# A change to a kernel

A Trainium2 kernel in raw Bass. Each change is traced through the code before it is run; then its result is given, and at the end why.

## The inputs

From the reference program:

~~~python
D_MODEL = 1024
BATCH = 1
SEQ = 256
DEPTH = 2
N_HEADS = 16
HEAD_DIM = D_MODEL // N_HEADS
D_FF = ((8 * D_MODEL // 3 + 127) // 128) * 128
CONV_WIDTH = 3
Q_BLOCK = 128
N_MIXERS = 2
N_MOD = 6
RMS_EPS = 1e-6
N_SB_LAYERS = (DEPTH + 1) // 2
N_FOX_LAYERS = DEPTH // 2
GRID_W = 64
CTX_LEN = 256
N_MIXERS_2 = 4
NORM_EPS = 1e-6
ROPE_THETA = 10000.0
HEAD_DIM_2 = 64
BLOCK = 128
NEG_INF = -1e30
DIFF_HEADS = D_MODEL // (2 * HEAD_DIM_2)
DIFF_V_DIM = 2 * HEAD_DIM_2
DIFF_QK_WIDTH = 2 * DIFF_HEADS * HEAD_DIM_2
DIFF_V_WIDTH = DIFF_HEADS * DIFF_V_DIM
SHORT_CONV_W = 3
WIN_Q_HEADS = D_MODEL // HEAD_DIM_2
WIN_KV_HEADS = 4
WIN_GROUP = WIN_Q_HEADS // WIN_KV_HEADS
WINDOW = 128
SPAN = BLOCK + 2 * WINDOW
CONF_CONV_W = 31
D_FF_2 = -(-(8 * D_MODEL) // (3 * 256)) * 256
_drawn_inputs = setup_inputs
def setup_inputs(seed=0):
    out = dict(first_inputs(seed))
    for name, value in second_inputs(seed + 1).items():
        if name != "x":
            out[name + "_2"] = value
    return out
def setup_inputs(seed=0):
    import zlib
    import numpy as np
    out = dict(_drawn_inputs(seed))
    spreads = {}
    factors = {'g_ffn_post': 2.685,
     'b_conv': 6.979,
     'norm2_2': 3.083,
     'diff_q_norm_2': 8.0,
     'diff_k_norm_2': 8.0,
     'diff_lam_q1_2': 64.0,
     'diff_lam_k1_2': 64.0,
     'diff_lam_q2_2': 8.0,
     'diff_lam_k2_2': 8.0,
     'diff_subln_2': 5.291}
    for name, (base, spread) in spreads.items():
        noise = np.random.default_rng([zlib.crc32(name.encode()), seed]).standard_normal(out[name].shape)
        drawn = base * np.exp(spread * noise) if base else spread * noise
        out[name] = jnp.asarray(drawn.astype(out[name].dtype))
    for name, factor in factors.items():
        out[name] = (out[name] * factor).astype(out[name].dtype)
    return out
~~~

## The kernel

This version passes the check below. Parts that the changes do not touch are left out, as marked.

~~~python
import numpy as np
from contextlib import ExitStack
import concourse.bass as bass
from concourse import mybir
D, S, FF, H, P = 1024, 256, 2816, 16, 128
KT, FT = D // P, FF // P
EPS = 1e-6
NRAW, NSPL = 4, 6
LAYERS = 4
LAM_INIT = 0.8 - 0.6 * float(np.exp(-0.3 * 0))
NEG = -1e30
SM = {}
def _layout():
    at = 0
    for name, n in [(f"g{l}{k}", 8) for l in range(4) for k in "af"] + \
            [(f"gp{l}{k}", 8) for l in range(2) for k in "af"] + \
            [(f"b{l}{p}", 8) for l in range(4) for p in range(6)] + \
            [(f"wc{l}{k}", FT) for l in range(2) for k in range(3)] + [(f"bc{l}", FT) for l in range(2)] + \
# ... lines 19 to 24 left out
HALF = {}
# ... lines 26 to 28 left out
        HALF[key] = len(HALF)
def _order():
    start = {}
    for l in range(LAYERS):
# ... lines 33 to 45 left out
        elif l == 2:
            for g in range(6):
                half, kind = g // 3, g % 3
                for q in range(2):
                    _chunk("qkv2", 4 * kind + 2 * half + q, ("d", g, q, 0), ("d", g, q, 1))
# ... lines 51 to 54 left out
        for i in range(4):
            _chunk(f"wo{l}", i, ("wo", l, 2 * i), ("wo", l, 2 * i + 1))
# ... lines 57 to 60 left out
        for i in range(11):
            _chunk(f"down{l}", i, ("down", l, 2 * i), ("down", l, 2 * i + 1))
# ... lines 63 to 66 left out
CHUNK_OF = {n: (c, n - halves[0]) for c, (_, _, halves) in enumerate(CHUNKS) for n in halves}
# ... lines 68 to 86 left out
def _spread(groups, places, first=0, end=None):
    steps = [(l, p, j) for l, p in groups for j in range(8)][first:end]
    for i, step in enumerate(steps):
        MODS_AT.setdefault(places[i * len(places) // len(steps)], []).append(step)
def _plan():
    def heads(l, first, last):
        return [("head", l, s) for s in range(first, last)]
    def halves(first, last):
        return [("lo", n) for n in range(first, last)]
    _spread([(0, 2), (0, 3)], [("head", 0, s + d) for s in range(0, 12, 2) for d in (0, 1, 1)])
    _spread([(0, 4)], heads(0, 13, 17))
    _spread([(0, 5), (1, 1), (1, 0)], halves(START["ffn", 0] + 4, START["ffn", 0] + 46))
    _spread([(1, 2), (1, 3)], halves(START["ffn", 0] + 46, START["ffn", 0] + 66))
    _spread([(1, 4), (1, 5)], heads(1, 0, 16))
    _spread([(2, 1)], halves(START["ffn", 1] + 8, START["ffn", 1] + 46))
    _spread([(2, 0), (2, 2)], halves(START["ffn", 1] + 46, START["ffn", 1] + 64))
    _spread([(2, 3)], heads(2, 6, 10))
    _spread([(2, 4)], heads(2, 16, 19))
    _spread([(2, 5), (3, 1), (3, 0)], halves(START["ffn", 2] + 6, START["ffn", 2] + 44), 0, 20)
    _spread([(3, 0), (3, 2), (3, 3)], halves(START["ffn", 2] + 44, START["ffn", 2] + 62), 4, 24)
    _spread([(3, 4)], halves(START["mix", 3] + 6, START["ffn", 3] - 4))
    _spread([(3, 5)], halves(START["ffn", 3] + 8, START["ffn", 3] + 44))
_plan()
def _order_of_steps():
    steps = list(STEPS_FIRST)
# ... lines 112 to 117 left out
def _mod_counts():
    for l, p, j in _order_of_steps():
        for c in rows_of(l, p):
# ... lines 121 to 124 left out
            elif j == 7:
# ... lines 126 to 130 left out
def _gate_loads():
    for gate, after, then in (
            ((0, 2), ("wo", 0, 6), ("gate", 0, 0, 0)), ((0, 5), ("down", 0, 14), ("down", 0, 18)),
            ((1, 2), ("q", 1, 3, 0), ("k", 1, 3, 0)), ((1, 5), ("gate", 1, 7, 0), ("gate", 1, 9, 0)),
            ((2, 2), ("d", 4, 0, 0), ("d", 5, 0, 0)), ((2, 5), ("down", 2, 14), ("down", 2, 18)),
            ((3, 2), ("c", 2, 0), ("c", 3, 0)), ((3, 5), ("down", 3, 16), ("down", 3, 20))):
        GATE_OUT["w", CHUNK_OF[HALF[after]][0]] = gate
        GATE_IN["w", CHUNK_OF[HALF[then]][0]] = gate
# ... lines 139 to 158 left out
def build(nc, A, out):
# ... lines 160 to 162 left out
    with stack:
# ... lines 164 to 169 left out
        with nc.sbuf_tensor("att", [P, 10240], f32) as att, nc.sbuf_tensor("oHL", [P, 2, KT, S], f32r) as oHL:
            pass
        aHL = sb("aHL", [P, 2, FT, S], f32r)
        sb("fill", [P, 14336 - 2 * FT * S], f32)
# ... lines 174 to 177 left out
        hHL = sb("hHL", [P, KT, 2, S], f32r)
# ... lines 179 to 198 left out
        mat = stack.enter_context(nc.psum_tensor("mat", [P, 8, 512], f32))
# ... lines 200 to 204 left out
        s_half, s_prod, s_tile, s_tr, s_trc, s_gate_row = (sem(n) for n in (
            "s_half", "s_prod", "s_tile", "s_tr", "s_trc", "s_gate_row"))
# ... lines 207 to 209 left out
        s_step, s_mod, s_take, s_gate_out, s_gate_in = (sem(n) for n in (
            "s_step", "s_mod", "s_take", "s_gate_out", "s_gate_in"))
# ... lines 212 to 230 left out
        aH, aL = aHL[:, 0], aHL[:, 1]
        hH, hL = hHL[:, :, 0], hHL[:, :, 1]
        oH, oL = oHL[:, 0], oHL[:, 1]
        qT = att[:, 0:2048].rearrange("p (k t) -> p k t", k=8)
        kT = att[:, 2048:4096].rearrange("p (k t) -> p k t", k=8)
        v01 = att[:, 4096:6144].rearrange("p (t d) -> p t d", t=2)
        kT2 = att[:, 2048:6144].rearrange("p (k t) -> p k t", k=8)
        v2 = att[:, 6144:10240].rearrange("p (t d) -> p t d", t=4)
        cx = begin[:, 11264:13312].rearrange("p (t d) -> p t d", t=2)
        zs = [att[:, 6144 + 384 * i:6144 + 384 * i + 384] for i in range(4)]
        ws = [att[:, 6144 + 384 * i:6144 + 384 * i + 384] for i in range(4, 10)]
        def forget_w(h):
            return ws[h % 3]
        def forget_mask(h):
            return ws[3 + h % 3]
        def forget_sums_of(four):
            if four < 2:
                return xn[:, four, :]
            return tmp[:, 4 * four - 8:4 * four - 6, :].rearrange("p a b -> p (a b)")
        def forget_sums(h):
            return forget_sums_of(h // 4)[:, 256 * (h % 4):256 * (h % 4) + 256]
        tab_rope, tab_qkg, tab_lam = xn[:, 0, 0:512], xn[:, 0, 512:768], xn[:, 0, 768:1024]
        tab_prod = xn[:, 1, 0:128]
        start_loads = [begin[:, 2048 * i:2048 * i + 2048] for i in (0, 1, 2, 4, 5, 6)]
        pads = att[:, 0:1032].rearrange("p (b i t) -> p b i t", b=2, i=2)
        one_row = ones[0:H, 0:1].to_broadcast([H, S])
        pe, act, dve, pool, sp = nc.tensor, nc.scalar, nc.vector, nc.gpsimd, nc.sync
        def bank(b):
            return mat[:, b, :]
# ... lines 260 to 265 stand in the diff
            return PARTED_BANKS[(2 * j + up) % 3]
        def parted_count(l, j):
            return 11 * (l - PARTED[0]) + j
        def high_part(b):
            return mat[:, b:b + 2, 0:256]
        def low_part(b):
            return mat[:, b:b + 2, 256:512]
        def row_bank(l, p):
            return bank(4) if l in PARTED and p == 5 else bank(6)
        CTX_BANK = (5, 7, 4, 6)
        MOD_ROW = [6 * (b // 2) + 3 * (b % 2) for b in range(8)]
        MOD_AT = [0] + [max(FIN_AT[b // 2, 3 * (b % 2) + i, rows_of(b // 2, 3 * (b % 2) + i)[0]] for i in range(2))
                        for b in range(1, 8)]
        CTX_ROW, CTX_AT = 24, max(FIN_AT[2, 0, 2], FIN_AT[2, 1, 2])
        def post_stat(b, t, c):
            return st[:, 8 * (b % 6) + 2 * t + c:8 * (b % 6) + 2 * t + c + 1]
        def norm_sum(b, t, c):
            return st[:, 8 * (b % 6) + 4 + 2 * t + c:8 * (b % 6) + 4 + 2 * t + c + 1]
        def pair_by(b, t, p):
# ... lines 285 to 291 stand in the diff
                if t == 0:
# ... lines 293 to 301 stand in the diff
        for b in range(9):
            low, by_tile = 1 <= b <= 4, b in BY_TILE
            if b == 0:
                squares = [("x", 0, 1), ("x", 1, 1)]
            elif b == 8:
                squares = []
            elif by_tile:
                squares = [("o", 0, 0), ("o", 0, 1), ("x", 0, 0), ("x", 0, 1), ("o", 1, 1), ("x", 1, 0), ("x", 1, 1)]
            elif low:
                squares = [(kind, t, c) for t in range(2) for kind in "ox" for c in range(2)]
            else:
                squares = [("x", t, c) for t in range(2) for c in range(2)]
            for key in squares:
                SQ[(b,) + key] = len(SQ) + 1
                if b:
                    sums += 1 if key[2] == 0 else 2
                    POW[(b,) + key] = sums
            if b == 0:
                rows = ["xn0"]
            elif b == 8:
                rows = ["b00", "c00", "b01", "c01", "b10", "c10", "b11", "c11"]
            elif by_tile:
# ... lines 324 to 331 stand in the diff
                for kt in range(KT):
                    TMA[0, kt] = HH[0, kt] = HL[0, kt] = kt + 1
                TR[0, 0], TR[0, 1] = 1, 2
                continue
            if b == 8:
                continue
# ... lines 338 to 353 stand in the diff
                PROD["v", b // 2] = len(PROD) + 1
            for t, c in ((0, 0), (0, 1), (1, 0)):
                if not (b in BY_TILE and t):
                    PROD[b, t, c] = len(PROD) + 1
        def turned(b, t, p, copy=0):
            if pair_by(b, t, p) == "both":
                return TR[b, t, p, copy]
            return TR[b, t, p] if (b, t, p) in TR else TR[b, t, p + 1]
        UNIT = {key: u for u, key in enumerate(UNIT_LIST)}
        TILE = {}
        for g, t in UNIT_LIST:
            if t < UNITS[g] - 1:
                TILE[g, t] = len(TILE) + 1
        QKU, ROPV, ROPP = {}, {}, {}
        for g, t in UNIT_LIST:
            if g % 3 < 2:
                QKU[g, t] = len(QKU)
                if t < 2:
                    ROPV[g, t] = 2 * len(ROPV) + 2
                ROPP[g, t] = len(ROPP) + 1
        QK_LIST = list(QKU)
        def ends_group(u):
            return u < len(UNIT_LIST) and UNIT_LIST[u][1] == UNITS[UNIT_LIST[u][0]] - 1
        def unit_bank(u):
            return u % 2
        def unit_tile(i):
# ... lines 380 to 402 left out
        def sync_program():
            sp.dma_start(cB[:, 0, :], A["crow"][0:1, :].to_broadcast([P, D])).then_inc(s_cin[0], 16)
            for f, item in enumerate(FETCHES):
# ... lines 406 to 432 left out
                if item in GATE_IN:
# ... lines 434 to 436 left out
                    if l > 0:
                        sp.wait_ge(s_row, ROW[2 * l - 1 + gate % 2, "b11"])
# ... lines 439 to 443 left out
                if item == ("w", CHUNK_OF[HALF["v", 0, KT - 1]][0]):
# ... lines 445 to 460 left out
                if item == ("w", CHUNK_OF[HALF["gate", 1, 2, 0]][0]):
                    sp.wait_ge(s_half, HALF["wo", 1, KT - 1] + 1)
                    sp.dma_start(cx, A["ctx"].rearrange("o (t p) d -> p (o t) d", p=P)).then_inc(s_ctx, 16)
            sp.wait_ge(s_row, ROW[8, "c01"])
# ... lines 465 to 474 left out
        def boundary_product(first, b, ahead):
            for late in range(2):
                for i in range(2):
                    n = first + i
# ... lines 479 to 482 left out
                    for k in range(4 * late, 4 * late + 4):
# ... lines 484 to 487 left out
                        m = pe.matmul(o, wl[:, k, :], hH[:, k, :], start=False, stop=(k == KT - 1 and i == 1))
# ... lines 489 to 492 left out
        def parted_step(o, wh, wl, k):
# ... lines 494 to 497 left out
            return pe.matmul(o, wh, both_parts(k), start=False, stop=(k == KT - 1))
        def parted_boundary(first, b, ahead):
            for late in range(2):
                for i in range(2):
                    n = first + i
# ... lines 503 to 511 left out
        def parted_product(first, b):
            for i in range(2):
                n = first + i
                pe.wait_ge(s_lo, n + 1)
                wh, wl = (w.rearrange("p (k n) -> p k n", k=8) for w in split_weights(n))
                for k in range(KT):
                    m = parted_step(bank(b + i), wh[:, k, :], wl[:, k, :], k)
                m.then_inc(s_half, 1)
        def feature_product(first, b, between=None, tiles=2):
            for i in range(tiles):
                n = first + i
                pe.wait_ge(s_lo, n + 1)
                wh, wl = (w.rearrange("p (k n) -> p k n", k=8) for w in split_weights(n))
                o = bank(b)[:, 256 * i:256 * i + 256]
                for k in range(KT):
                    pe.matmul(o, wh[:, k, :], hH[:, k, :], start=(k == 0), stop=False)
                    pe.matmul(o, wh[:, k, :], hL[:, k, :], start=False, stop=False)
                    m = pe.matmul(o, wl[:, k, :], hH[:, k, :], start=False, stop=(k == KT - 1))
                m.then_inc(s_half, 1)
                if i == 0 and between:
                    between()
        def token_order(nk, groups, split=2):
            k0 = 0
            for i, n in enumerate(groups):
                ks = range(k0, k0 + 2 * n)
                k0 += 2 * n
                if i == len(groups) - 1 and split:
                    for t in range(2):
                        yield from ((k, t, c) for c in range(2) for k in ks) if t < split else ((k, t) for k in ks)
                elif n == 1 and k0 < nk:
                    yield from ((k, t) for k in ks for t in range(2))
                else:
                    yield from ((k, t) for t in range(2) for k in ks)
# ... lines 545 to 552 stand in the diff
                    if t == 0:
                        pe.wait_ge(s_lo, n + 1)
                    ready(k, t)
                wh, wl = split_weights(n)
                left, low = sH[:, k, P * t:P * t + P], sL[:, k, P * t:P * t + P]
                for c in chunks:
                    pe.matmul(bank(2 * t + c), left, wh[:, 512 * c:512 * c + 512], start=(k == 0), stop=False)
                for c in chunks:
                    pe.matmul(bank(2 * t + c), left, wl[:, 512 * c:512 * c + 512], start=False, stop=False)
                for c in chunks:
                    m = pe.matmul(bank(2 * t + c), low, wh[:, 512 * c:512 * c + 512], start=False,
                                  stop=(k == nk - 1))
                if t == 1 and chunks[-1] == 1:
                    m.then_inc(s_half, 1)
                elif k == nk - 1:
# ... lines 568 to 573 stand in the diff
                pe.wait_ge(s_row, ROW[b, f"xn{t}{p // 2}"])
                o, at = pair_bank(b, t, p, copy)
                for j in range(2):
# ... lines 577 to 585 stand in the diff
                gate_row(3, 2)
            for p in range(2):
                for copy in range(2):
                    transposes(b, 1, p, p, copy)
            pe.wait_ge(s_tmd, TMD[b, 0, 3])
            transposes(b, 1, 2, 3)
        def by_tile_begin(b):
            transposes(b, 0, 0, 0, 0)
            transposes(b, 0, 0, 0, 1)
            transposes(b, 0, 1, 1)
        def by_tile_second(b):
            pe.wait_ge(s_hh, HH[b, 0, 0])
            transposes(b, 1, 0, 1)
            pe.wait_ge(s_tmd, TMD[b, 0, 0])
            transposes(b, 1, 2, 3)
        def start_tile(k):
            return bank(4 + k // 2)[:, 256 * (k % 2):256 * (k % 2) + 256]
        def tensor_program():
            pe.wait_ge(s_const, 1)
            for t in range(2):
                if t == 0:
                    pe.wait_ge(s_row, ROW[0, "xn0"])
                else:
                    pe.wait_ge(s_xn1, 1)
                for k in range(KT):
                    m = pe.transpose(start_tile(k)[:, P * t:P * t + P], xn[:, t, P * k:P * k + P], ident[:, :])
                m.then_inc(s_tr, 1)
            for l in range(LAYERS):
                def o_ready(k, t):
                    if t == 0 and l < 2:
                        pe.wait_ge(s_ol, 8 * l + k + 1)
                    elif t == 0 and k % 2 == 0:
                        pe.wait_ge(s_ol, 16 + 4 * (l - 2) + k // 2 + 1)
                    if k == 0 and l == 0:
                        pe.wait_ge(s_w, 16 if t else 10)
                    if (k, t) == (0, 0) and l == 1:
                        pe.wait_ge(s_max, 24)
                        pe.wait_ge(s_w, H + 9)
                    if k == 0 and l == 2:
                        pe.wait_ge(s_ol, 16 + 2)
                    if k == 0 and l == 3:
                        pe.wait_ge(s_row, ROW[6, "b11"])
                order = token_order(KT, [1, 1, 1, 1] if l == 2 else [1, 1, 2])
                if l == 0:
                    order = [(k, 0) for k in range(6)] + [(k, 1) for k in range(4)] + \
                        [(k, 0, c) for c in range(2) for k in (6, 7)] + [(k, 1, c) for c in range(2) for k in range(4, 8)]
# ... lines 632 to 638 stand in the diff
                    tensor_differential(wo)
                else:
                    tensor_short_conv()
                for _ in wo:
                    pass
                tensor_boundary(2 * l + 1)
                for j in range(11):
                    if l in PARTED:
                        if j >= 2:
                            pe.wait_ge(s_usum, parted_count(l, j - 2) + 1)
                        if j == 0:
                            parted_boundary(HALF["gate", l, j, 0], parted_bank(j, 0), 2 * l + 1)
                        else:
                            parted_product(HALF["gate", l, j, 0], parted_bank(j, 0))
                        if j > 0:
                            pe.wait_ge(s_gsum, parted_count(l, j - 1) + 1)
                        parted_product(HALF["up", l, j, 0], parted_bank(j, 1))
                        continue
                    if j > 0:
                        pe.wait_ge(s_gconv, 2 * (11 * l + j))
                    if j == 0:
                        boundary_product(HALF["gate", l, j, 0], 4, 2 * l + 1)
                    else:
                        feature_product(HALF["gate", l, j, 0], 4)
                    if j > 0:
                        pe.wait_ge(s_mul, 11 * l + j)
                    feature_product(HALF["up", l, j, 0], 7)
                def a_ready(k, t):
                    if t == 0 and k % 2 == 0:
                        pe.wait_ge(s_al, 11 * l + k // 2 + 1)
                    if k == 0:
                        pe.wait_ge(s_row, ROW[2 * l + 1, "b11"])
                    if k == 0 and l in PARTED:
# ... lines 672 to 678 stand in the diff
                    tensor_boundary(6)
        def start_product(q):
            n = HALF["qk", q]
            pe.wait_ge(s_lo, n + 1)
            if q == 0:
                pe.wait_ge(s_spare, 1)
            wh, wl = (w.rearrange("p (k n) -> p k n", k=2) for w in split_weights(n))
            for i in range(2):
                k = 2 * q + i
                pe.wait_ge(s_hl, k + 1)
                for f in range(4):
                    o = bank((4, 7)[f // 2])[:, 256 * (f % 2):256 * (f % 2) + 256]
                    ws = slice(P * f, P * f + P)
                    pe.matmul(o, wh[:, i, ws], hH[:, k, :], start=(k == 0 and f % 2 == 0), stop=False)
                    pe.matmul(o, wh[:, i, ws], hL[:, k, :], start=False, stop=False)
                    m = pe.matmul(o, wl[:, i, ws], hH[:, k, :], start=False, stop=(k == KT - 1 and f % 2 == 1))
            m.then_inc(s_half, 1)
        def tensor_causal(l, wo):
            b = 2 * l
            def h_ready(k, t):
                if l == 0 and t == 0:
                    pe.wait_ge(s_hl, k + 1)
                if l > 0 and k % 2 == 0:
                    pe.wait_ge(s_hl, HL[b, t, k // 2])
                if k == 0 and l > 0:
                    pe.wait_ge(s_row, ROW[b, "b11" if t else "b01"])
            v = token_parts([HALF["v", l, k] for k in range(KT)], KT, token_order(KT, [3, 1] if l else [1, 1, 1, 1], 0), hH, hL,
                            h_ready, then={(0, 0): lambda: transposes(b, 0, 2, 3), (4, 0): lambda: by_tile_second(b)} if l
# ... lines 707 to 732 left out
            if l == 0:
                tensor_stick_last(wo)
            while l == 1 and at < H + 4:
                step(at)
                if 13 <= at < 18:
                    next(wo)
                    next(wo)
                if at == 18:
                    next(wo)
# ... lines 742 to 783 left out
        def tensor_stick_breaking(step):
# ... lines 785 to 791 left out
            elif pair > 0:
                stick_values(pair - 1)
        def tensor_stick_last(wo):
            stick_sums(5)
            stick_scores(6)
            next(wo)
            next(wo)
            stick_values(5)
            stick_scores(7)
            for _ in range(3):
                next(wo)
            stick_sums(6)
            next(wo)
            stick_sums(7)
            stick_values(6)
            next(wo)
# ... lines 808 to 843 left out
        def tensor_differential(wo):
            parts = {20: 1, 21: 1, 22: 1, 23: 1, 24: 1, 25: 2, 26: 1, 27: 2, 28: 2}
            for u in range(SLOTS):
                if u < len(UNIT_LIST):
                    tensor_unit(u)
                for _ in range(parts.get(u, 0)):
                    next(wo)
# ... lines 851 to 864 left out
        def tensor_unit(u):
            g, t = UNIT_LIST[u]
            tt, o = t % 2, bank(unit_bank(u))
            sH, sL = (hH, hL) if t < 2 else (oH, oL)
            if u == 0:
                pe.wait_ge(s_row, ROW[4, "b01"])
            if u >= 2:
                pe.wait_ge(s_dev, u - 1)
            for i in range(4):
# ... lines 874 to 881 left out
                for j in range(2):
                    k = 2 * i + j
                    left, low = sH[:, k, P * tt:P * tt + P], sL[:, k, P * tt:P * tt + P]
                    pe.matmul(o, left, wh[:, j, :], start=(k == 0), stop=False)
                    pe.matmul(o, left, wl[:, j, :], start=False, stop=False)
                    m = pe.matmul(o, low, wh[:, j, :], start=False, stop=(k == KT - 1))
                if t == UNITS[g] - 1:
                    m.then_inc(s_half, 1)
                elif i == 3:
# ... lines 891 to 905 left out
        def tensor_turn(g, t):
            i = QKU[g, t]
            if i == 0:
                pe.wait_ge(s_row, ROW[4, "b11"])
# ... lines 910 to 961 left out
        def tensor_short_conv():
            for j in range(4):
                for i, name in enumerate("cub"):
                    f = 3 * j + i
                    if f > 1:
# ... lines 967 to 969 left out
                        elif i_ == 1:
# ... lines 971 to 993 left out
        def scalar_pair(b, t, *pairs):
            for p in pairs:
                both = pair_by(b, t, p) == "both"
                o, at = pair_bank(b, t, p)
                act.wait_ge(s_tr, turned(b, t, p))
                act.wait_ge(s_mod, MOD_AT[b])
                for j in range(2):
                    kt, row = 2 * p + j, MOD_ROW[b]
                    y = hH[:, kt, P * t:P * t + P] if both else tmp[:, 2 * t + p // 2, 256 * (p % 2) + P * j:][:, 0:P]
                    m = act.activation(y, bank(o)[:, at + P * j:at + P * j + P], ACT.Identity,
                                       bias=modc[:, row, kt:kt + 1], scale=modc[:, row + 1, kt:kt + 1])
                m.then_inc(s_hh if both else s_tma, 1)
        def pair_tile(t, p):
            return tmp[:, 2 * t + p // 2, 256 * (p % 2):256 * (p % 2) + 256].rearrange("p (a b) -> p a b", a=2)
        def scalar_high(b, t, *pairs):
            for p in pairs:
                if pair_by(b, t, p) == "act":
                    act.wait_ge(s_tma, TMA[b, t, p])
                else:
                    act.wait_ge(s_tmd, TMD[b, t, p])
                act.activation(hH[:, 2 * p:2 * p + 2, P * t:P * t + P], pair_tile(t, p), ACT.Copy).then_inc(s_hh, 1)
        def wait_product(engine, b, t, c):
            if t == 1 and (c == 1 or b in BY_TILE):
# ... lines 1017 to 1019 left out
        def scalar_square(b, kind, t, c):
            whole = kind == "o" and b in BY_TILE and t == 1
            cs = slice(0, 1024) if whole else slice(512 * c, 512 * c + 512)
            if kind == "o":
                wait_product(act, b, t, c)
                src, y = (mat[:, 2:4, :], two(xn[:, 1, :])) if whole else (bank(2 * t + c), xn[:, t, cs])
            else:
                act.wait_ge(s_row, ROW[b, f"c{t}{c}"])
                src, y = x[:, t, cs], xn[:, t, cs]
            at = (post_stat if kind == "o" else norm_sum)(b, t, c)
            act.activation(y, src, ACT.Square, accum_out=at).then_inc(s_sq, 1)
            act.wait_ge(s_sq, SQ[b, kind, t, c])
            if c == 0:
                act.activation(at, at, ACT.Identity, bias=epsc[:, :], scale=1.0 / D).then_inc(s_pow, 1)
                return
            ahead = epsc[:, :]
            if not whole:
                act.wait_ge(s_pow, POW[b, kind, t, 0])
                ahead = (post_stat if kind == "o" else norm_sum)(b, t, 0)
            act.activation(at, at, ACT.Ln, bias=ahead, scale=1.0 / D).then_inc(s_pow, 1)
            act.wait_ge(s_pow, POW[b, kind, t, 1] - 1)
            act.activation(at, at, ACT.Exp, scale=-0.5).then_inc(s_pow, 1)
        def scalar_boundary(b, early=0):
            low = b <= 4
            if low:
                scalar_square(b, "o", 0, 0)
                hi(early)
                scalar_square(b, "o", 0, 1)
                hi(early)
            scalar_square(b, "x", 0, 0)
# ... lines 1050 to 1065 stand in the diff
                scalar_high(b, 1, p)
            if b == 3:
                gate_taken(1, 5)
            if b == 6:
                gate_taken(3, 2)
            hi(4)
        def scalar_by_tile(b):
            scalar_square(b, "o", 0, 0)
            scalar_square(b, "o", 0, 1)
            hi(1)
            scalar_square(b, "x", 0, 0)
            scalar_square(b, "x", 0, 1)
            hi(1)
            scalar_pair(b, 0, 0)
            scalar_square(b, "o", 1, 1)
            scalar_pair(b, 0, 1)
            scalar_high(b, 0, 1)
            if b == 2:
                hi(1)
            scalar_pair(b, 0, 2)
            scalar_high(b, 0, 2)
            if b == 2:
                scalar_square(b, "x", 1, 0)
                scalar_square(b, "x", 1, 1)
                hi(1)
            scalar_pair(b, 0, 3)
# ... lines 1092 to 1104 left out
        def scalar_program():
# ... lines 1106 to 1131 left out
            for l in range(LAYERS):
                if l < 2:
                    scalar_causal(l)
                elif l == 2:
# ... lines 1136 to 1159 left out
                elif l == 2:
                    scalar_boundary(6)
        def scalar_causal(l):
# ... lines 1163 to 1171 left out
            for t in range(2):
                if t == 0:
                    act.wait_ge(s_prod, PROD["v", l])
                else:
                    act.wait_ge(s_half, HALF["v", l, KT - 1] + 1)
# ... lines 1177 to 1214 left out
        def scalar_out(l, h):
# ... lines 1216 to 1222 left out
            act.activation(oH[:, h // 2, :], out_tile(h), ACT.Copy).then_inc(s_oh, 1)
# ... lines 1224 to 1234 left out
        def scalar_stick_breaking(step):
# ... lines 1236 to 1242 left out
            elif pair > 0:
# ... lines 1244 to 1306 left out
        def scalar_unit(u):
# ... lines 1308 to 1312 left out
            if g % 3 == 2:
                half = g // 3
                act.activation(v2[:, t, 512 * half:512 * half + 512], bank(unit_bank(u)), ACT.Copy).then_inc(s_dev, 1)
# ... lines 1316 to 1328 left out
        def scalar_ctx(t):
# ... lines 1330 to 1338 left out
            for g in range(2):
# ... lines 1340 to 1343 left out
                act.activation(oH[:, 4 * g:4 * g + 4, P * t:P * t + P],
                               ctx_tile(2 * t + g).rearrange("p (a b) -> p a b", a=4), ACT.Copy).then_inc(s_ch, 1)
        def scalar_turn(g, t):
            i, half = QKU[g, t], g // 3
            act.wait_ge(s_qkt, i + 1)
            dst = (qT if g % 3 == 0 else kT2)[:, 4 * half:4 * half + 4, P * t:P * t + P]
            act.activation(dst, bank(turn_bank(i)).rearrange("p (a b) -> p a b", a=4), ACT.Copy).then_inc(s_qke, 1)
        def scalar_diff_out(i):
            act.wait_ge(s_feat, i + 1)
            act.activation(oH[:, 2 * i:2 * i + 2, :], two(bank(OUT_BANK[i])), ACT.Copy).then_inc(s_oh, 1)
# ... lines 1354 to 1377 left out
        def scalar_short_conv():
            for j in range(4):
# ... lines 1380 to 1386 left out
                act.activation(oH[:, 2 * j:2 * j + 2, :], two(tmp[:, j % 3, :]), ACT.Copy).then_inc(s_oh, 1)
# ... lines 1388 to 1392 left out
        def scalar_parted(l, j):
# ... lines 1394 to 1407 left out
            act.activation(aH[:, 2 * j:2 * j + 2, :], two(y), ACT.Copy).then_inc(s_ah, 1)
        def scalar_ffn(l):
            for j in range(11):
# ... lines 1411 to 1432 left out
                act.activation(aH[:, 2 * j:2 * j + 2, :], two(y), ACT.Copy).then_inc(s_ah, 1)
# ... lines 1434 to 1445 left out
        def mod_step(l, p, j):
# ... lines 1447 to 1458 left out
            for c in rows_of(l, p):
# ... lines 1460 to 1462 left out
                last = c == rows_of(l, p)[-1]
                if not last and STEP_AT[l, p, j, c] > 2:
                    dve.wait_ge(s_step, STEP_AT[l, p, j, c] - 2)
                dve.scalar_tensor_tensor(out=src if last else prod[:, :], in0=src, scalar=1.0, in1=cB[:, c, :], op0=ALU.mult,
# ... lines 1467 to 1485 left out
        def start_columns(q):
            at = slice(2 * q, 2 * q + 2)
            b, g = ([SM[name][0] + 2 * q for name in names] for names in (("b00", "b01"), ("g0a",)))
# ... lines 1489 to 1497 left out
        def vector_pair(b, t, p):
            row, (o, at) = MOD_ROW[b], pair_bank(b, t, p, int(pair_by(b, t, p) == "both"))
            dve.wait_ge(s_tr, turned(b, t, p, 1))
            dve.wait_ge(s_mod, MOD_AT[b])
            for j in range(2):
                kt = 2 * p + j
                m = dve.tensor_scalar(pair_tile(t, p)[:, j], bank(o)[:, at + P * j:at + P * j + P],
                                      modc[:, row + 1, kt:kt + 1], modc[:, row, kt:kt + 1], ALU.mult, ALU.add)
            m.then_inc(s_tmd, 1)
        def vector_low(b, t, *pairs):
            for p in pairs:
                dve.wait_ge(s_hh, HH[b, t, p])
                if pair_by(b, t, p) == "both":
                    dve.wait_ge(s_tmd, TMD[b, t, p])
                at = (slice(None), slice(2 * p, 2 * p + 2), slice(P * t, P * t + P))
                dve.tensor_tensor(out=hL[at], in0=pair_tile(t, p), in1=hH[at].bitcast(f32), op=ALU.subtract
                                  ).then_inc(s_hl, 1)
        def vector_gated(b, t, c):
# ... lines 1516 to 1521 left out
            if b in BY_TILE and t == 1:
                m = dve.tensor_tensor(out=two(xn[:, 1, :]), in0=mat[:, 2:4, :], in1=two(gtb[:, g, :]), op=ALU.mult)
            else:
                cs = slice(512 * c, 512 * c + 512)
                m = dve.tensor_tensor(out=xn[:, t, cs], in0=bank(2 * t + c), in1=gtb[:, g, cs], op=ALU.mult)
            m.then_inc(s_row, 1)
        def vector_added(b, t, c):
            cs = slice(512 * c, 512 * c + 512)
            dve.wait_ge(s_row, ROW[b, f"b{t}1" if b in BY_TILE and t else f"b{t}{c}"])
            if b <= 4:
                dve.wait_ge(s_pow, POW[b, "o", t, 1])
                m = dve.scalar_tensor_tensor(out=x[:, t, cs], in0=xn[:, t, cs], scalar=post_stat(b, t, 1), in1=x[:, t, cs],
                                             op0=ALU.mult, op1=ALU.add)
            else:
                m = dve.tensor_tensor(out=x[:, t, cs], in0=x[:, t, cs], in1=xn[:, t, cs], op=ALU.add)
            m.then_inc(s_row, 1)
        def vector_scale(b, t):
            dve.wait_ge(s_pow, POW[b, "x", t, 1])
            for c in range(2):
                cs = slice(512 * c, 512 * c + 512)
                dve.tensor_scalar(xn[:, t, cs], x[:, t, cs], norm_sum(b, t, 1), None, ALU.mult).then_inc(s_row, 1)
        def vector_boundary(b, early=0):
            if b <= 4:
                vector_gated(b, 0, 0)
                lo(early)
                vector_gated(b, 0, 1)
                vector_added(b, 0, 0)
                vector_added(b, 0, 1)
# ... lines 1550 to 1555 stand in the diff
            else:
# ... lines 1557 to 1574 stand in the diff
        def vector_by_tile(b):
            vector_gated(b, 0, 0)
            vector_gated(b, 0, 1)
            vector_added(b, 0, 0)
            vector_added(b, 0, 1)
            lo(1)
            vector_scale(b, 0)
            vector_pair(b, 0, 0)
            vector_low(b, 0, 0)
            vector_gated(b, 1, 1)
            vector_low(b, 0, 1)
            lo(1)
            vector_added(b, 1, 0)
            vector_added(b, 1, 1)
            vector_low(b, 0, 2)
            if b == 2:
                lo(1)
                vector_scale(b, 1)
                lo(1)
                vector_low(b, 0, 3)
            else:
                vector_low(b, 0, 3)
                vector_scale(b, 1)
                lo(1)
            vector_pair(b, 1, 2)
            vector_low(b, 1, 0)
            vector_pair(b, 1, 3)
            vector_low(b, 1, 1, 2, 3)
# ... lines 1603 to 1607 left out
        def vector_program():
# ... lines 1609 to 1629 left out
            for l in range(LAYERS):
                if l < 2:
                    vector_causal(l)
                elif l == 2:
# ... lines 1634 to 1650 left out
                elif l == 2:
# ... lines 1652 to 1722 left out
        def vector_out(l, h):
# ... lines 1724 to 1726 left out
            dve.tensor_tensor(out=oL[:, h // 2, :], in0=out_tile(h), in1=oH[:, h // 2, :].bitcast(f32), op=ALU.subtract
# ... lines 1728 to 1824 left out
        def vector_ctx_low(t):
            for g in range(2):
                dve.wait_ge(s_ch, 2 * t + g + 1)
                at = (slice(None), slice(4 * g, 4 * g + 4), slice(P * t, P * t + P))
                dve.tensor_tensor(out=oL[at], in0=ctx_tile(2 * t + g).rearrange("p (a b) -> p a b", a=4),
                                  in1=oH[at].bitcast(f32), op=ALU.subtract).then_inc(s_cl, 1)
# ... lines 1831 to 1868 left out
        def vector_diff_out(i):
            dve.wait_ge(s_oh, 16 + i + 1)
            dve.tensor_tensor(out=oL[:, 2 * i:2 * i + 2, :], in0=two(bank(OUT_BANK[i])), in1=oH[:, 2 * i:2 * i + 2, :].bitcast(f32),
# ... lines 1872 to 1897 left out
        def vector_short_conv():
            dve.memset(att[:, 0:1032], 0.0).then_inc(s_pad, 1)
            dve.wait_ge(s_pad, 1)
            for j in range(4):
# ... lines 1902 to 1927 left out
                dve.tensor_tensor(out=oL[:, 2 * j:2 * j + 2, :], in0=yv, in1=oH[:, 2 * j:2 * j + 2, :].bitcast(f32),
                                  op=ALU.subtract).then_inc(s_ol, 1)
                lo(1)
        def vector_ffn(l):
            for j in range(11):
# ... lines 1933 to 1965 left out
                dve.tensor_tensor(out=aL[:, 2 * j:2 * j + 2, :], in0=y, in1=aH[:, 2 * j:2 * j + 2, :].bitcast(f32),
# ... lines 1967 to 2021 left out
def kernel(**inputs):
# ... lines 2023 to 2025 left out
    I = {k: np.asarray(v) for k, v in inputs.items() if k.startswith(("win_", "cf_")) is False}
# ... lines 2027 to 2035 left out
    for l in range(4):
# ... lines 2037 to 2039 left out
        if b == 0:
# ... lines 2041 to 2045 left out
            arrays[f"wo{l}"] = tok(I["w_o"][i])
            arrays[f"gate{l}"] = feat(I["w_ffn_gate"][i])
            arrays[f"up{l}"] = feat(I["w_ffn_up"][i])
            arrays[f"down{l}"] = tok(I["w_ffn_down"][i])
        else:
# ... lines 2051 to 2056 left out
            arrays[f"wo{l}"] = tok(I["diff_w_o_2"][0] if i == 0 else I["sc_w_out_2"][0])
            arrays[f"gate{l}"] = feat(I["ffn_w_gate_up_2"][i][:, :FF])
            arrays[f"up{l}"] = feat(I["ffn_w_gate_up_2"][i][:, FF:])
            arrays[f"down{l}"] = tok(I["ffn_w_down_2"][i])
# ... lines 2061 to 2110 left out
~~~

## The check

Each version is built for the chip and then run in the instruction-level simulator with its race detector on. The run must end, and the outputs must be finite and agree with the reference within bounds. A version can fail by a data race, a semaphore race, a deadlock, NaN or inf, wrong values, a read of memory that it has not written, or a refusal by the build. The simulator fills memory that was never written with NaN and refuses most reads of bytes that still belong to an earlier tile. The race detector takes semaphore waits and drains, with what follows from them, as order. Queue order serves between TensorE's matmuls and transposes, except in the row-tile case below; on another engine it does not order a compute instruction's write after an earlier compute instruction's read, whatever the distance. It also counts as data races, when nothing orders them, two engines on one PSUM bank and 32-partition quadrant, reads included; two matmuls from different row tiles of one tiling mode into one bank and quadrant; and two Pool instructions in which different Q7 cores both read or both write the same 16 partitions, the cores being counted from each operand's start partition. A wait on an engine's compute instruction covers its earlier compute instructions. Most reads of SBUF or PSUM bytes last written under another tensor's name are refused, padding included.

## Change 1, to the kernel above

~~~diff
--- before.py
+++ after.py
@@ -260,6 +260,7 @@
         def two(v):
             return v.rearrange("p (a b) -> p a b", a=2)
         BY_TILE = (2, 4)
+        TURNED_AHEAD = {1: 1, 3: 1, 6: 2, 7: 2}
         PARTED = (2, 3)
         PARTED_BANKS = (5, 0, 2)
         def parted_bank(j, up):
@@ -285,7 +286,7 @@
             if b in BY_TILE:
                 return "both" if (t, p) == (0, 0) else "act" if t == 0 or p < 2 else "dve"
             if t == 0:
-                return "act" if p < 2 else "dve"
+                return "act" if p == 0 else "dve"
             return "both" if p < 2 else "act"
         def pair_bank(b, t, p, copy=0):
             if b in BY_TILE:
@@ -293,9 +294,23 @@
                     return ((4, 6)[copy], 0) if p == 0 else (5, 0) if p == 1 else (7, 256 * (p - 2))
                 return (4, 256 * p) if p < 2 else (6, 256 * (p - 2))
             if t == 0:
-                return (4, 256 * p) if p < 2 else (7, 256 * (p - 2))
+                return (4 + p, 0) if p < 2 else (7, 256 * (p - 2))
             return (2 * p + copy, 0) if p < 2 else (7, 256 * (p - 2))
         PAIRS = [(0, p) for p in range(4)] + [(1, p) for p in range(4)]
+        def high_order(b):
+            if b in BY_TILE:
+                return PAIRS
+            if b == 5:
+                return [(0, 0), (1, 0), (0, 1), (1, 1), (0, 2), (0, 3), (1, 2), (1, 3)]
+            return [(0, 0), (0, 1), (0, 2), (1, 0), (1, 1), (0, 3), (1, 2), (1, 3)]
+        def low_order(b):
+            if b in BY_TILE:
+                return PAIRS
+            if b == 5:
+                return [(0, 0), (1, 0), (0, 1), (1, 1), (0, 2), (0, 3), (1, 2), (1, 3)]
+            return [(0, 0), (0, 1), (1, 0), (1, 1), (0, 2), (0, 3), (1, 2), (1, 3)]
+        def taken_order(b):
+            return [(0, 1), (1, 0), (0, 2), (1, 1), (0, 3)] if b == 5 else PAIRS
         SQ, POW, ROW, PROD = {}, {}, {}, {}
         TMA, TMD, HH, HL, TR = {}, {}, {}, {}, {}
         sums = 0
@@ -324,8 +339,10 @@
                 rows = ["b00", "b01", "c00", "c01", "xn00", "xn01", "b11", "c10", "c11", "xn10", "xn11"]
             elif low:
                 rows = ["b00", "b01", "c00", "c01", "xn00", "xn01", "b10", "b11", "c10", "c11", "xn10", "xn11"]
+            elif b == 5:
+                rows = ["b00", "c00", "b01", "c01", "b10", "c10", "b11", "c11", "xn00", "xn01", "xn10", "xn11"]
             else:
-                rows = ["b00", "c00", "b01", "c01", "b10", "c10", "xn00", "xn01", "b11", "c11", "xn10", "xn11"]
+                rows = ["b00", "c00", "b01", "c01", "xn00", "xn01", "b10", "c10", "b11", "c11", "xn10", "xn11"]
             for name in rows:
                 ROW[b, name] = len(ROW) + 1
             if b == 0:
@@ -338,16 +355,17 @@
             for t, p in PAIRS:
                 if pair_by(b, t, p) == "act":
                     TMA[b, t, p] = len(TMA) + 1
-                else:
+            for t, p in taken_order(b):
+                if pair_by(b, t, p) != "act":
                     TMD[b, t, p] = len(TMD) + 1
-            for t, p in PAIRS if by_tile else [(0, 0), (0, 1), (0, 2), (1, 0), (1, 1), (0, 3), (1, 2), (1, 3)]:
+            for t, p in high_order(b):
                 HH[b, t, p] = len(HH) + 1
-            for t, p in PAIRS if by_tile else [(0, 0), (0, 1), (1, 0), (1, 1), (0, 2), (0, 3), (1, 2), (1, 3)]:
+            for t, p in low_order(b):
                 HL[b, t, p] = len(HL) + 1
             for t, p in PAIRS:
                 if pair_by(b, t, p) == "both":
                     TR[b, t, p, 0], TR[b, t, p, 1] = len(TR) + 1, len(TR) + 2
-                elif p % 2 or (by_tile and (t, p) == (0, 1)):
+                elif p % 2 or (t, p) == (0, 1 if by_tile else 0):
                     TR[b, t, p] = len(TR) + 1
         for b in range(1, 9):
             if b % 2 and b < 4:
@@ -545,8 +563,9 @@
         def token_product(*args, **kwargs):
             for _ in token_parts(*args, **kwargs):
                 pass
-        def token_parts(halves, nk, order, sH, sL, ready, then=None):
-            for k, t, *half in order:
+        def token_parts(halves, nk, order, sH, sL, ready, then=None, turned_ahead=None):
+            order = list(order)
+            for behind, (k, t, *half) in zip(range(len(order) - 1, -1, -1), order):
                 n = halves[k]
                 chunks = half or (0, 1)
                 if chunks[0] == 0:
@@ -568,6 +587,8 @@
                     m.then_inc(s_prod, 1)
                 if then and (k, t) in then:
                     then[k, t]()
+                if turned_ahead in TURNED_AHEAD and behind == TURNED_AHEAD[turned_ahead]:
+                    first_turned(turned_ahead)
                 yield k, t
         def transposes(b, t, first, last, copy=0):
             for p in range(first, last + 1):
@@ -577,9 +598,12 @@
                     m = pe.transpose(bank(o)[:, at + P * j:at + P * j + P], xn[:, t, (2 * p + j) * P:(2 * p + j + 1) * P],
                                      ident[:, :])
             m.then_inc(s_tr, 1)
+        def first_turned(b):
+            for first, last in ((0, 0), (1, 1), (2, 3)):
+                transposes(b, 0, first, last)
         def tensor_boundary(b):
-            transposes(b, 0, 0, 1)
-            transposes(b, 0, 2, 3)
+            if b not in TURNED_AHEAD:
+                first_turned(b)
             if b == 3:
                 gate_row(1, 5)
             if b == 6:
@@ -632,7 +656,8 @@
                 elif l == 1:
                     order = [(k, t) for k in range(4) for t in range(2)] + [(4, 0), (5, 0)] + \
                         [(k, 0, c) for c in range(2) for k in (6, 7)] + [(k, 1, c) for c in range(2) for k in range(4, 8)]
-                wo = token_parts(range(HALF["wo", l, 0], HALF["wo", l, 0] + KT), KT, order, oH, oL, o_ready)
+                wo = token_parts(range(HALF["wo", l, 0], HALF["wo", l, 0] + KT), KT, order, oH, oL, o_ready,
+                                 turned_ahead=2 * l + 1)
                 if l < 2:
                     tensor_causal(l, wo)
                 elif l == 2:
@@ -672,7 +697,8 @@
                         pe.wait_ge(s_gsum if t else s_usum, parted_count(l, 10 if t else 9) + 1)
                 if l != 1:
                     gate_row(l, 5)
-                token_product(range(HALF["down", l, 0], HALF["down", l, 0] + FT), FT, token_order(FT, [1] * 9 + [2], 1 if l < 2 else 2), aH, aL, a_ready)
+                token_product(range(HALF["down", l, 0], HALF["down", l, 0] + FT), FT, token_order(FT, [1] * 9 + [2], 1 if l < 2 else 2), aH, aL, a_ready,
+                              turned_ahead=2 * l + 2)
                 if l < 2:
                     by_tile_begin(2 * l + 2)
                 elif l == 2:
@@ -1050,16 +1076,29 @@
             scalar_square(b, "x", 0, 1)
             if low:
                 scalar_square(b, "o", 1, 0)
+                scalar_pair(b, 0, 0)
                 scalar_square(b, "o", 1, 1)
+                scalar_high(b, 0, 0, 1)
+                scalar_square(b, "x", 1, 0)
+                scalar_square(b, "x", 1, 1)
+                scalar_high(b, 0, 2)
+                scalar_pair(b, 1, 0, 1)
+            elif b == 5:
+                scalar_square(b, "x", 1, 0)
+                scalar_square(b, "x", 1, 1)
+                scalar_pair(b, 0, 0)
+                scalar_high(b, 0, 0)
+                scalar_pair(b, 1, 0)
+                scalar_high(b, 0, 1)
+                scalar_pair(b, 1, 1)
+                scalar_high(b, 0, 2)
+            else:
                 scalar_pair(b, 0, 0)
                 scalar_square(b, "x", 1, 0)
-            else:
-                scalar_square(b, "x", 1, 0)
-                scalar_pair(b, 0, 0)
-            scalar_square(b, "x", 1, 1)
-            scalar_pair(b, 0, 1)
-            scalar_high(b, 0, 0, 1, 2)
-            scalar_pair(b, 1, 0, 1)
+                scalar_high(b, 0, 0)
+                scalar_square(b, "x", 1, 1)
+                scalar_high(b, 0, 1, 2)
+                scalar_pair(b, 1, 0, 1)
             scalar_high(b, 0, 3)
             for p in (2, 3):
                 scalar_pair(b, 1, p)
@@ -1550,6 +1589,8 @@
                 lo(early)
                 vector_scale(b, 0)
                 vector_gated(b, 1, 0)
+                vector_pair(b, 0, 1)
+                vector_pair(b, 0, 2)
                 vector_gated(b, 1, 1)
                 vector_added(b, 1, 0)
                 vector_added(b, 1, 1)
@@ -1557,18 +1598,34 @@
                 for c in range(2):
                     vector_gated(b, 0, c)
                     vector_added(b, 0, c)
+                if b != 5:
+                    vector_scale(b, 0)
                 vector_gated(b, 1, 0)
                 vector_added(b, 1, 0)
-                vector_scale(b, 0)
+                if b != 5:
+                    vector_pair(b, 0, 1)
+                    vector_pair(b, 0, 2)
                 vector_gated(b, 1, 1)
                 vector_added(b, 1, 1)
-            vector_pair(b, 0, 2)
-            vector_pair(b, 0, 3)
-            vector_scale(b, 1)
-            vector_low(b, 0, 0, 1)
-            for p in range(2):
-                vector_pair(b, 1, p)
-                vector_low(b, 1, p)
+            if b == 5:
+                vector_scale(b, 0)
+                vector_pair(b, 0, 1)
+                vector_scale(b, 1)
+                vector_pair(b, 1, 0)
+                vector_low(b, 0, 0)
+                vector_low(b, 1, 0)
+                vector_pair(b, 0, 2)
+                vector_pair(b, 1, 1)
+                vector_low(b, 0, 1)
+                vector_low(b, 1, 1)
+                vector_pair(b, 0, 3)
+            else:
+                vector_pair(b, 0, 3)
+                vector_low(b, 0, 0, 1)
+                vector_scale(b, 1)
+                for p in range(2):
+                    vector_pair(b, 1, p)
+                    vector_low(b, 1, p)
             vector_low(b, 0, 2, 3)
             vector_low(b, 1, 2, 3)
             lo(4)
~~~

### Trace

1. Hunks in order.
- `TURNED_AHEAD = {1: 1, 3: 1, 6: 2, 7: 2}` is new.
- `pair_by` gives (0,1) to the vector engine; `pair_bank` moves (0,1) from bank 4 to bank 5.
- `high_order`, `low_order` and `taken_order` now number HH, HL and TMD.
- ROW order changes for b=5 and for b=6, 7.
- TR gains a count for (0,0).
- `token_parts` may call `first_turned` one or two steps before its end; `tensor_boundary` skips it then.
- Both `wo` and `down` pass `turned_ahead`.
- `scalar_boundary` and `vector_boundary` are reordered. Semaphores: s_tr, s_tma, s_tmd, s_hh, s_hl, s_row, s_sq, s_pow.

2. Does the s_tr numbering match TensorE's issue? For a boundary outside BY_TILE, TR gets (0,0), (0,1), (0,3), then (1,0) copies 0 and 1, (1,1) copies 0 and 1, then (1,3). `first_turned` increments after pairs 0, 1 and 2-3. The t=1 loop gives four increments, and `transposes(b, 1, 2, 3)` one. Eight match eight. `turned(b,0,2)` is not in TR, so it takes (0,3). In BY_TILE the (0,0) key is "both" and (0,1) still counts, as before.

3. s_tmd. For b=1, 3, 6, 7 the non-act pairs are (0,1), (0,2), (0,3), (1,0), (1,1), and the vector code issues exactly that. For b=5 `taken_order` says 01, 10, 02, 11, 03; the vector code calls 01, 10, 02, 11, 03. s_tma loses (0,1) and is now (0,0), (1,2), (1,3).

4. s_hh. Low b: high 00, 01, 02, pairs 10, 11, high 03, then 12, 13, which is the list. b=6, 7 give the same list. b=5: high 00, pair 10, high 01, pair 11, high 02, high 03: equal. s_hl: b=5 has 00, 10, 01, 11, 02, 03, 12, 13; the others have 00, 01, 10, 11, 02, 03, 12, 13. Both equal `low_order`. In each list (1,p) comes after (0,p), so a wait on (1,p) still covers both tiles.

5. s_row and the square counts. b=5 issues b00 c00 b01 c01 b10 c10 b11 c11, then xn00 to xn11. b=6, 7 issue scale 0 after c01, then b10 c10 b11 c11, then xn1. Low b has scale 0 before gated(1,0), as its unchanged list says. Squares: low b runs o10, o11, x10, x11 with other work between; b≥5 runs x00, x01, x10, x11. SQ and POW hold.

6. Can the early transposes deadlock? For l=0 the order ends with eight half steps of t=1, the last being (4..7,1,1). `behind == 1` falls after (6,1,1). `first_turned` waits for xn00 and xn01. These need products (0,0) and (0,1), long issued. The next vector item, gated(1,0), needs the s_prod increment at (7,1,0), four steps back. Gated(1,1) needs (7,1,1), which follows the transposes and needs nothing from them. The l=1 order ends alike. For b=6, `down` ends (18..21,1,1) and the call follows (19,1,1). For b=7 it follows (5,1,1).

7. Do `lo(early)` or earlier splits need a slot freed only by the withheld steps? NSPL is 6, so half L+m (L the last half of the product) would need half L+m-6. With one withheld, halves to L-1 are consumed and m up to 5 is served; with two withheld, m up to 4. The bodies of `hi` and `lo` and the values of `early` are left out. The plan's starting offsets (4 at ffn 0, 8 at ffn 1, 6 at mix 3, 8 at ffn 3), less the closing `lo(4)`, suggest 0, 4, 2 and 4 halves ahead. All fit, b=7 exactly. This is inference, so some doubt stays.

8. Bank 5 as a new target: are its former readers finished? TensorE waits for xn00 from the vector engine. `vector_scale` waited for POW from ScalarE. That covers every program-earlier vector and scalar read of bank 5, and of banks 4 and 7. The open product lies in banks 0 to 3, so no first-matmul flag touches it.

9. Who overwrites bank 5 next? With l=2, 3, `parted_boundary` starts in `parted_bank(0, 0)`, that is 5. Its reader is `vector_pair(b, 0, 1)`. At b=5 that comes before `vector_scale(b, 1)`, and at b=7 too. The t=1 transposes wait for xn10, so TensorE has the read covered before it reaches the product. The left-out waits are not needed. For b=6 the same holds ahead of the short convolution.

10. Same-bank pairs of engines. Bank 4 is read by ScalarE alone, bank 5 by the vector engine alone. Bank 7 is finished with one increment after pair 3, and only then read by the vector engine. TensorE rewrites it after `TMD[b, 0, 3]`, which at b=5 is the fifth count and issued last, and elsewhere follows 01 and 02. ScalarE reads bank 7 only after TR (1,3). Banks 0 to 3 at t=1 are written after xn10, behind gated(1,1); the o squares are covered through POW.

11. Cross waits at b=5. Vector: pair 01, scale 1, pair 10, low 00 (high 00 needs only pair 00), low 10 (pair 10 of ScalarE needs xn10, given), pair 02, pair 11, low 01 (high 01 needs TMD 01), low 11, pair 03. ScalarE's high 03 waits for count five, and its pair 11 precedes that. No cycle. At b=7, low 01 waits for high 01 behind square x11, which needs c11, already issued. At b=1, 3, high 00 stands behind o11, which needs only the product's end.

12. `tmp` written by the vector engine at (0,1): its own older reads need order. The write waits for s_tr, incremented after TensorE waited for xn00, which follows those reads. hH and hL writes also follow s_tr, hence earlier TensorE reads. ScalarE's scratch squares at t=1 write xn[:,1] only, away from the early transposes of xn[:,0]. The earlier scale 0 at b=6, 7 overwrites xn[:,0] after POW x01, itself after c01, so `vector_added` has read it.

13. MOD_AT for the earlier vector pairs: for b=1 groups (0,3) and (0,4) are planned within heads, for b=3 (1,3) and (1,4) likewise, all before the boundary. `None in TURNED_AHEAD` is false, and `list(order)` takes generators and lists.

14. Weighing: all counts agree, and no race was found. The riskiest access is the early transposes, with bank 5; the `ROW[b, "xn.."]` wait in `transposes` closes it. The remaining risk is a slot deadlock in unseen `hi`/`lo` code, where the margin appears chosen for it. The forecast is a pass.

Verdict before the run: it passes the check (chance of passing: 84 in 100).

### Result

The version passed the check. It also gave the right result on a Trainium2 chip.

## Why change 1 passed

A near version failed with a data race:

~~~text
PsumBankConflict: PSUM bank conflict (core 0): DVE READ(mat) and the earlier PE WRITE(mat) both use PSUM bank 7, partitions 0-31, and nothing orders them: the earlier instruction is PE instruction #758 and engine DVE is only synchronized with PE instructions through #756.
Prior Instruction I-1557 :  PE Matmult out=[dt.float32@mat_set+3968:[[4096, 128], [1, 128]]] in=[dt.float32@ident_set:[[128, 128], [1, 128]], dt.float32@xn_set+896:[[2048, 128], [1, 128]]] start_tensor_calc=True stop_tensor_calc=True is_transpose=True tile_size=(128, 128) tile_position=(0, 0)  update:S[s_tr]++1
[cut]
~~~

From that version to this one:

~~~diff
--- before.py
+++ after.py
@@ -366,5 +366,5 @@
                 if pair_by(b, t, p) == "both":
                     TR[b, t, p, 0], TR[b, t, p, 1] = len(TR) + 1, len(TR) + 2
-                elif p % 2 or (not by_tile and t == 0):
+                elif p % 2 or (t, p) == (0, 1 if by_tile else 0):
                     TR[b, t, p] = len(TR) + 1
         for b in range(1, 9):
@@ -600,6 +600,6 @@
             m.then_inc(s_tr, 1)
         def first_turned(b):
-            for p in range(4):
-                transposes(b, 0, p, p)
+            for first, last in ((0, 0), (1, 1), (2, 3)):
+                transposes(b, 0, first, last)
         def tensor_boundary(b):
             if b not in TURNED_AHEAD:
~~~

The tightest place is bank 7. `pair_bank` puts (0,2) at `(7, 0)` and (0,3) at `(7, 256)`, and the vector engine now reads (0,2) early through `vector_pair(b, 0, 2)`. Columns differ, but the conflict rule goes by bank and 32-partition quadrant; both the PSUM page and the message say so.

The near version called `transposes(b, 0, p, p)` for each p and gave every t=0 pair its own TR count. The count for pair 2 let the vector engine read bank 7 while pair 3 was still being written there. The named write fits: mat offset 3968 is 7·512 + 384, and xn offset 896 is block 7, the second half of pair 3. The vector engine was synchronized only through #756, two transposes short of #758, which is where pair 2 would end.

Here `for first, last in ((0, 0), (1, 1), (2, 3))` increments once after pair 3. TR has no key (0,2), so `turned` returns `TR[b, t, p + 1]`, the count of (0,3). Pairs 0 and 1 may keep separate counts because `(4 + p, 0)` gives them banks 4 and 5. The numbering agrees with issue: three increments for t=0, then five for t=1. The chip run also gave the right result.

The trace in hindsight. The forecast was right. Steps 2 and 10 decided it: (0,2) takes the count of (0,3), and bank 7 "is finished with one increment after pair 3". Step 14 named bank 5 and the xn wait as riskiest; the near failure lay in bank 7. Step 6 says "four steps back"; from (6,1,1) to (7,1,0) is three. Step 13 says (1,3) and (1,4) "likewise" within heads; (1,3) is planned over `halves(START["ffn", 0] + 46, START["ffn", 0] + 66)`, only (1,4) over heads. Neither changes the result. Step 7 rested on left-out `hi` and `lo` bodies; the pass settles that no slot deadlock arises.

To carry over. When a reader of one part of a PSUM bank is moved earlier or given its own semaphore count, check that the count it waits for also covers every other write to that bank and quadrant still in progress, even in different columns.
